# A change to a kernel

A Trainium2 kernel in raw Bass. Each change is traced through the code before it is run; then its result is given, and at the end why.

## The inputs

From the reference program:

~~~python
D_MODEL = 1024
BATCH = 1
SEQ = 512
DEPTH = 2
GRID_W = 64
EPS = 1e-6
A_HEADS = 8
A_KV_HEADS = 2
A_HEAD_DIM = 64
A_GROUP = A_HEADS // A_KV_HEADS
A_BLOCK = 128
ROPE_THETA = 10000.0
ROPE_FREQS = A_HEAD_DIM // 4
DN_HEADS = 8
DN_DK = 64
DN_DV = 64
DN_CONV_W = 5
DN_CHUNK = 64
D_FF = 2816
FFN_CONV_W = 3
N_BRANCH = 2
A_Q = A_HEADS * A_HEAD_DIM
A_KV = A_KV_HEADS * A_HEAD_DIM
DN_QK = DN_HEADS * DN_DK
DN_V = DN_HEADS * DN_DV
SPLIT_SIZES = (A_Q, A_KV, A_KV, DN_QK, DN_QK, DN_V, 2 * DN_HEADS, 2 * DN_HEADS, DN_V, N_BRANCH * D_MODEL)
N_IN = A_Q + 2 * A_KV + 2 * DN_QK + 2 * DN_V + 4 * DN_HEADS + N_BRANCH * D_MODEL
N_MEM = 256
HEAD_DIM = 128
RET_HEADS = D_MODEL // (2 * HEAD_DIM)
RET_DK = HEAD_DIM
RET_DV = HEAD_DIM
RET_CHUNK = 128
ROPE_BASE = 10000.0
HG_HEADS = D_MODEL // (2 * HEAD_DIM)
HG_DK = HEAD_DIM
HG_DV = HEAD_DIM
HG_CHUNK = 64
F_FLOOR = 1e-6
DSA_HEADS = D_MODEL // HEAD_DIM
DSA_HD = HEAD_DIM
DSA_BRANCHES = ((128, 1), (512, 4), (2048, 16))
def setup_inputs(seed=0):
    out = dict(first_inputs(seed))
    for name, value in second_inputs(seed + 1).items():
        if name != "x":
            out[name + "_2"] = value
    return out
def setup_inputs(seed=0):
    import zlib
    import numpy as np
    out = dict(_drawn_inputs(seed))
    spreads = {}
    factors = {'q_norm_g': 8.0,
     'k_norm_g': 8.0,
     'ev_ret_norm_g_2': 7.442,
     'ev_hg_norm_g_2': 7.356,
     'od_q_norm_g_2': 8.0,
     'od_k_norm_g_2': 8.0,
     'xa_norm_g_2': 8.0,
     'xa_mem_norm_g_2': 8.0,
     'xa_q_norm_g_2': 8.0,
     'xa_k_norm_g_2': 8.0,
     'ffn_conv_b_2': 8.0}
    for name, (base, spread) in spreads.items():
        noise = np.random.default_rng([zlib.crc32(name.encode()), seed]).standard_normal(out[name].shape)
        drawn = base * np.exp(spread * noise) if base else spread * noise
        out[name] = jnp.asarray(drawn.astype(out[name].dtype))
    for name, factor in factors.items():
        out[name] = (out[name] * factor).astype(out[name].dtype)
    return out
~~~

## The kernel

This version passes the check below. Parts that the changes do not touch are left out, as marked.

~~~python
from contextlib import ExitStack, contextmanager
import numpy as np
import concourse.bass as bass
from concourse import mybir
P = 128
D_MODEL, SEQ, DEPTH = 1024, 512, 2
KB = D_MODEL // P
NCH = SEQ // P
EPS = 1e-6
A_HEADS, A_KV, A_HD = 8, 2, 64
DN_HEADS, DN_D, DN_CONV_W = 8, 64, 5
D_FF = 2816
# ... lines 13 to 43 left out
def build(nc, w_k8, w_k12, w_k10, xT, memT, par, cst, even, odd, outT, scratch, gate_rows, x_rows):
# ... lines 45 to 48 left out
    with ctx:
# ... lines 50 to 62 left out
        ACT_HI, ACT_LO, H_LO2, H_HI = views(("ACT_HI", 12 * SEQ), ("ACT_LO", 12 * SEQ), ("H_LO2", KB * SEQ),
# ... lines 64 to 79 left out
        FACTORS = sb("FACTORS", [P, SEQ])
# ... lines 81 to 87 left out
        PSUM = ctx.enter_context(nc.psum_tensor("PSUM", [P, 8 * SEQ], F))
# ... lines 89 to 110 left out
        h_hi, h_split = sem("h_hi"), sem("h_split")
# ... lines 112 to 119 left out
        normed, rot_done, qk_ready, factors_ready = sem("normed"), sem("rot_done"), sem("qk_ready"), sem("factors_ready")
# ... lines 121 to 136 left out
        class Need:
            def __init__(self):
                self.seen, self.turn, self.per = {}, None, {}
            def __call__(self, s, n=1):
                k = s.name
                self.seen[k] = self.seen.get(k, 0) + n
                if self.turn is None:
                    return self.seen[k]
                if k not in self.per:
                    raise AssertionError(f"{k} is not counted in this loop")
                return self.turn * self.per[k] + self.seen[k]
            skip = __call__
            @contextmanager
            def loop(self, eng, count, per):
                self.per = {s.name: n for s, n in per.items()}
                start = {k: self.seen.get(k, 0) for k in self.per}
# ... lines 153 to 156 left out
                moved = {k: self.seen.get(k, 0) - start[k] for k in self.per}
                assert moved == self.per, (moved, self.per)
                for k, n in self.per.items():
                    self.seen[k] = start[k] + n * count
                self.per = {}
        taken = {}
        def banks_taken(eng, need, stage):
            for b in range(4):
                eng.wait_ge(bank_free[b], taken[stage][b])
                need.seen[bank_free[b].name] = taken[stage][b]
        need_sp, need_pe, need_act, need_dve, need_pool = (Need() for _ in range(5))
        slot_free = [None] * SLOTS
        def gemm_sp(sp, src, first, slabs, width, halves=False, after=None, begin=None, skipped=0):
            turns, rest = slabs // SLOTS, slabs % SLOTS
            bank = [2 * (s % 2) + 1 if halves else s for s in range(SLOTS)]
            per = 2 if halves else 1
            before = [need_sp.seen.get(bank_full[bank[s]].name, 0) + (s // 2 if halves else 0) for s in range(SLOTS)]
# ... lines 174 to 196 left out
        def gates_sp(sp, first, l):
            base = [need_sp.seen[bank_full[b].name] for b in range(2)]
# ... lines 199 to 221 left out
                slot_free[s] = (bank_full[s % 2], base[s % 2] + (GATES - SLOTS + s) // 2 + 1)
            for b in range(2):
                need_sp.skip(bank_full[b], GATES // 2)
        def split_weights(pool, slabs, width=KB, first=None):
            need = need_pool
            def turn(count, first=None):
                for s in range(count):
                    if first is not None:
                        first(s)
                    raw, hi, lo = (t[s][:, 0:width * P] for t in (SLAB, W_HI, W_LO))
                    value = pool.to_reg(need(slab_in[s], 16))
                    apart(pool)
                    pool.wait_ge(slab_in[s], value)
                    nc.gpsimd.tensor_scalar(hi, raw, 1.0, 0.0, MUL, ADD).then_inc(pool_step, 1)
                    pool.wait_ge(pool_step, need(pool_step))
                    nc.gpsimd.tensor_tensor(lo, raw, hi.bitcast(F), SUB).then_inc(slab_split[s], 1)
            if first is not None:
                turn(SLOTS, first)
                slabs -= SLOTS
            with need.loop(pool, slabs // SLOTS, {slab_in[s]: 16 for s in range(SLOTS)} | {pool_step: SLOTS}):
                turn(SLOTS)
            turn(slabs % SLOTS)
        def whole_slabs(slabs):
            for s in range(SLOTS):
                need_pool.skip(slab_in[s], 16 * (slabs // SLOTS))
        def gemm_pe(pe, slabs, rhs, kb=KB, n=SEQ, halves=False, ready=None, between=None, norm=False, late=False):
            need = need_pe
            base = need.seen.get(ready.name, 0) if ready is not None and not callable(ready) else 0
            def parts_of(s):
                return [(s, 2 * (s % 2), 0, kb // 2), (s, 2 * (s % 2) + 1, kb // 2, kb)] if halves else [(s, s, 0, kb)]
            def opening():
                hi, lo = rhs
                def high(s, k, w, first=False):
                    mm(BANK[s][:, 0:n], tl(w[s], k), hi(k), start=first, stop=False)
                for s in range(2):
                    pe.wait_ge(bank_free[s], need(bank_free[s]))
                    if s == 0:
                        pe.wait_ge(pool_step, 1)
                    else:
                        pe.wait_ge(slab_split[s], need(slab_split[s]))
                    for k in range(kb):
                        pe.wait_ge(h_hi, k + 1)
                        high(s, k, W_HI, k == 0)
                    if s == 0:
                        pe.wait_ge(slab_split[s], need(slab_split[s]))
                    for k in range(kb):
                        high(s, k, W_LO)
                for s in range(2):
                    for k in range(kb):
                        pe.wait_ge(ready, base + k + 1)
                        last = mm(BANK[s][:, 0:n], tl(W_HI[s], k), lo(k), start=False, stop=k == kb - 1)
# ... lines 273 to 276 left out
                for s in range(2, SLOTS):
                    pe.wait_ge(slab_split[s], need(slab_split[s]))
                    pe.wait_ge(bank_free[s], need(bank_free[s]))
                    for k in range(kb):
                        if s == 2 and k == 2:
                            model_rows_pe(pe)
                        high(s, k, W_HI, k == 0)
                        mm(BANK[s][:, 0:n], tl(W_HI[s], k), lo(k), start=False, stop=False)
                        last = mm(BANK[s][:, 0:n], tl(W_LO[s], k), hi(k), start=False, stop=k == kb - 1)
                    last.then_inc(bank_full[s], 1)
                for s in range(SLOTS):
                    need.skip(slab_in[s], 16)
            def staggered():
                head = [(s, 2 * s, 0, kb // 2) if halves else (s, s, 0, kb - 2) for s in range(2)]
                tail = [(s, 2 * s + 1, kb // 2, kb) if halves else (s, s, kb - 2, kb) for s in range(2)]
                return head + tail
            def turn(count, between=None, norm=False, late=False):
                order = (staggered() if late else []) + [part for s in range(2 if late else 0, count) for part in parts_of(s)]
                for s, b, k0, k1 in order:
                    first = 0 if not halves or b % 2 == 0 else kb // 2
                    if k0 == 0:
                        pe.wait_ge(slab_split[s], need(slab_split[s]))
                        need.skip(slab_in[s], 16)
                    if k0 == first:
                        pe.wait_ge(bank_free[b], need(bank_free[b]))
                    out = BANK[b][:, 0:n]
                    final = kb // 2 if halves and b % 2 == 0 else kb
                    for k in range(k0, k1):
                        w_hi, w_lo = (t[s][:, k * P:(k + 1) * P] for t in (W_HI, W_LO))
                        if s == 0 and callable(ready):
                            pe.wait_ge(*ready(k))
                        elif s == 0 and ready is not None:
                            pe.wait_ge(ready, base + k + 1)
                        if s == 0 and norm and k == kb - 1:
                            model_sums_pe(pe)
                        mm(out, w_hi, rhs[0](k), start=k == first, stop=False)
                        mm(out, w_hi, rhs[1](k), start=False, stop=False)
                        last = mm(out, w_lo, rhs[0](k), start=False, stop=k == final - 1)
                    if k1 == final:
                        last.then_inc(bank_full[b], 1)
                    if k1 == kb:
                        if s == 1 and norm:
                            model_rows_pe(pe)
                        if between is not None:
                            between(s)
            per = {bank_free[b]: 2 if halves else 1 for b in range(4)} | {slab_in[s]: 16 for s in range(SLOTS)} | \
                {slab_split[s]: 1 for s in range(SLOTS)}
            whole = slabs // SLOTS
            if between is not None:
                for first in range(0, whole * SLOTS, SLOTS):
                    turn(SLOTS, lambda s: between(first + s), norm and first == 0)
            else:
                if late == "opening":
                    opening()
                    whole -= 1
                elif norm or late or whole == 1:
                    turn(SLOTS, norm=norm, late=late)
# ... lines 334 to 337 left out
                turn(slabs % SLOTS)
            if ready is not None and not callable(ready):
                need.skip(ready, kb)
# ... lines 341 to 346 left out
        def banks_idle(pe, stage):
            taken[stage] = [need_pe.seen[bank_free[b].name] + 1 for b in range(4)]
# ... lines 349 to 352 left out
        def skip_banks(need, turns, banks=(0, 1, 2, 3), n=1):
# ... lines 354 to 373 left out
        def model_act(act, gain, hi, stage=None):
            need = need_act
            added = need.seen.get(squares_added.name, 0)
            if stage is not None:
                nc.scalar.activation(STAT[:, 56:57], eps_col(1.0), ACT.Sqrt)
            for k in range(KB):
                if stage is None and k % 2 == 0:
                    act.wait_ge(gate_in[k // 2], 16)
                if stage is not None:
                    b = k % 4
                    act.wait_ge(bank_free[b], taken[stage][b] - (k < 4))
                    need.seen[bank_free[b].name] = taken[stage][b]
# ... lines 386 to 402 left out
        def model_sums_pe(pe):
# ... lines 404 to 406 left out
            squares_at[len(squares_at)] = need.seen.get(sq_done.name, 0)
# ... lines 408 to 416 left out
        def h_lo_dve(dve, k, lo, hi, x=None):
            dve.wait_ge(h_hi, need_dve(h_hi))
            nc.vector.tensor_tensor(lo(k), x(k) if x else blk(H, k), hi(k).bitcast(F), SUB).then_inc(h_split, 1)
        def model_dve(dve, gain, hi, lo, add=True):
            need = need_dve
            seen = squares_at[norms_seen[0]]
            norms_seen[0] += 1
            def add_square(k):
                dve.wait_ge(sq_done, seen + k)
# ... lines 426 to 428 left out
            for k in range(KB):
# ... lines 430 to 436 left out
                nc.vector.scalar_tensor_tensor(lo(k), xb, G(gain, k), hi(k).bitcast(F), MUL, SUB).then_inc(h_split, 1)
# ... lines 438 to 457 left out
        def tile_of(t):
            return lambda k: blk(t, k)
        SQS = [WORK[:, s * 1024:(s + 1) * 1024] for s in range(2)]
        ROOT = WORK[0:64, 2048:2048 + SEQ]
        def norm_blocks(first, heads, ones, eps, scale=1.0, gain=None, per=1, n=SEQ, src=None, sqs=None, root=None, ready=None,
                        by_head=False, tile=None):
            return dict(first=first, heads=heads, ones=ones, eps=eps, scale=scale, gain=gain, per=per, n=n, src=src,
                        sqs=sqs or SQS, root=ROOT if root is None else root, ready=ready, by_head=by_head, tile=tile)
        def norm_square(c, h, j):
            return c["src"](h) if c["src"] else norm_tile(c, h, j)
        def norm_plan(specs):
            return [(c, i, h) for i, c in enumerate(specs) for h in range(c["heads"])]
        def norm_width(c):
            return 2 if c["ones"] == "half" else 1
        def norm_rows(specs):
            return max(c["heads"] * norm_width(c) for c in specs)
# ... lines 474 to 477 left out
            at = CST["pick2" if w == 2 else "pick1"][0] + (64 - w) - (32 * i + h * w)
            return CONST[:, at:at + 64]
        def rstd_col(specs, i, row, t):
            w = norm_rows(specs)
            return RSTD[:, (t * 2 + i) * w + row:(t * 2 + i) * w + row + 1]
        def norms_act(act, *specs, between=None):
            need = need_act
            between = between or (lambda b: None)
            plan = norm_plan(specs)
            done = need.seen.get(ss_done.name, 0)
            for b, (c, i, h) in enumerate(plan):
                n = c["n"]
                between(b)
                if b >= 2:
                    act.wait_ge(ss_done, done + b - 1)
                for j in range(c["per"]):
                    last = nc.scalar.activation(c["sqs"][b % 2][:, j * n:(j + 1) * n], norm_square(c, h, j), ACT.Square)
                last.then_inc(sq_done, 1)
            between(len(plan))
            act.wait_ge(ss_done, need(ss_done, len(plan)))
            for i, c in enumerate(specs):
                last = nc.scalar.activation(c["root"][32 * i:32 * i + 32, :], BANK[4][32 * i:32 * i + 32, :], ACT.Sqrt, scale=c["scale"],
# ... lines 500 to 506 stand in the diff
            between("first")
            if seed is not None:
                mm(BANK[4][0:64, :], C("ident")[0:64, 0:64], seed, start=True, stop=False, skip_group_check=True)
            for b, (c, i, h) in enumerate(plan):
                n = c["n"]
                between(("square", b))
                pe.wait_ge(sq_done, need(sq_done))
                for j in range(c["per"]):
                    last = mm(BANK[4][0:64, 0:n], norm_pick(c, i, h), c["sqs"][b % 2][:, j * n:(j + 1) * n], start=b == 0 and j == 0 and seed is None,
                              stop=b == len(plan) - 1 and j == c["per"] - 1, skip_group_check=True)
                last.then_inc(ss_done, 1)
            between("sums")
            pe.wait_ge(root_done, need(root_done))
            for t in range(NCH):
                last = mm(BANK[2][:, t * 64:(t + 1) * 64], specs[0]["root"][:, t * P:(t + 1) * P], C("ident")[0:64, 0:64], start=True, stop=True)
            last.then_inc(turned, 1)
            between("turned")
            pe.wait_ge(rstd_ready, need(rstd_ready))
            before = need.seen.get(normed.name, 0)
            for b, (c, i, h) in enumerate(plan):
                if b >= 2:
                    pe.wait_ge(normed, before + b - 1)
                w = norm_width(c)
                rows = P // w
                for t in range(c["n"] // P):
                    for hh in range(w):
# ... lines 533 to 539 stand in the diff
            w = norm_rows(specs)
            dve.wait_ge(turned, need(turned))
            nc.vector.reciprocal(RSTD[:, 0:8 * w].rearrange("p (t i r) -> p t i r", t=NCH, i=2),
                                 BANK[2][:, 0:256].rearrange("p (t i r) -> p t i r", t=NCH, i=2)[:, :, :, 0:w]).then_inc(rstd_ready, 1)
            for b, (c, i, h) in enumerate(plan):
                n = c["n"]
                dve.wait_ge(gain_psum, need(gain_psum))
                if c["ready"]:
                    dve.wait_ge(*c["ready"](h))
                for j in range(c["per"]):
                    x = norm_tile(c, h, j)
                    if c["gain"] is None:
                        last = nc.vector.tensor_tensor(x, x, BANK[gains[b % 2]][:, 0:n], MUL)
                    else:
                        last = nc.vector.scalar_tensor_tensor(x, x, G(c["gain"], h if c["by_head"] else j), BANK[gains[b % 2]][:, 0:n], MUL, MUL)
                last.then_inc(normed, 1)
                if b and between is not None:
                    between(b - 1)
            dve.wait_ge(normed, need(normed, len(plan)))
        def norms_done(act):
            act.wait_ge(normed, need_act.seen[normed.name])
        PROB = [WORK[:, t * SEQ:(t + 1) * SEQ] for t in range(2)]
# ... lines 562 to 688 left out
        def w_in_pe(pe):
            gemm_pe(pe, W_IN_SLABS, h_parts(H_LO2), ready=h_split, norm=True, late="opening" if delta_l[0] == 0 else False)
# ... lines 691 to 736 left out
        def grid_act(act):
# ... lines 738 to 741 left out
            def between(b):
# ... lines 743 to 746 left out
            norms_act(act, *grid_norms(delta_l[0]), between=between)
# ... lines 748 to 774 left out
        def grid_pe(pe):
# ... lines 776 to 818 left out
            def between(place):
# ... lines 820 to 825 left out
            norms_pe(pe, *grid_norms(l), gains=GRID_GAINS, between=between)
# ... lines 827 to 850 left out
            for b in range(2):
                pe.wait_ge(bank_free[b], need.seen[bank_free[b].name] + 1)
        def grid_dve(dve, l):
            need = need_dve
            banks_taken(dve, need, f"grid{l}")
            norms_dve(dve, *grid_norms(l), gains=GRID_GAINS)
# ... lines 857 to 1047 left out
        QUERY_ROWS = FACTORS[0:64, :]
        def y_norm(l):
            return norm_blocks(6, PAIRS, "half", 64 * EPS, 1.0 / DN_D, src=lambda p: BANK[p][:], ready=lambda p: nth("oz", p + 1),
                               sqs=[DX[:, 0:SEQ], DX[:, SEQ:]], root=VTOK[0:64, :])
# ... lines 1052 to 1067 left out
        def delta_act(act):
# ... lines 1069 to 1120 left out
            nc.scalar.activation(QUERY_ROWS, BANK[0][0:64, :], ACT.Copy, scale=DN_D * DN_D * EPS).then_inc(dn["square_roots"], 1)
# ... lines 1122 to 1178 left out
            norms_act(act, y_norm(l))
        def delta_pe(pe):
# ... lines 1181 to 1254 left out
            for p in range(PAIRS):
                last = mm(BANK[0][0:64, :], norm_pick(y_norm(l), 0, p), QUERY_SQ[p], start=p == 0, stop=p == PAIRS - 1)
# ... lines 1257 to 1325 left out
            for g in range(2):
# ... lines 1327 to 1329 left out
                for step in range(NCH):
                    order = [(c, p, d, step if d == 0 else NCH - 1 - step) for c, p, d in chains]
                    if step:
                        for c, p, d, n in order:
                            pe.wait_ge(*nth("s", 12 * g + 4 * (step - 1) + c + 1))
                            mm(BANK[4 + c][:, 0:P], tl(A(10 + p), n), ST_[c], start=True, stop=True).then_inc(dn["ks"], 1)
                        for c, p, d, n in order:
                            mm(tl(BANK[p], n), ST_[c], tl(qdec(p, d), n), start=False, stop=False, skip_group_check=True)
                    for c, p, d, n in order:
                        if step:
                            pe.wait_ge(*nth("r", 12 * g + 4 * (step - 1) + c + 1))
                        elif g:
                            pe.wait_ge(*nth("vz", 16 * (g - 1) + 12 + c + 1))
                        rhs = RR_[c] if step else tl(A(14 + p), n)
                        for hh in range(2):
                            last = mm(BANK[4 + c][:, P + hh * 64:P + hh * 64 + 64], tl(mat(p, d), hh * NCH + n), rhs[:, hh * 64:hh * 64 + 64],
                                      start=True, stop=True)
                        last.then_inc(dn["vn"], 1)
                    for c, p, d, n in order:
                        pe.wait_ge(*nth("vz", 16 * g + 4 * step + c + 1))
                        if step < NCH - 1:
                            mm(BANK[4 + c][:, 2 * P:3 * P], tl(kdec(p, d), n), VN_[c], start=True, stop=True).then_inc(dn["su"], 1)
                    for c, p, d, n in order:
                        for hh in range(2):
# ... lines 1354 to 1360 stand in the diff
                dve.wait_ge(*nth("tok_psum", p + 1))
                by_row = KEY_NORM.rearrange("p (n h) -> p n h", n=NCH)[:, :, 2 * p:2 * p + 2].unsqueeze(3).broadcast_to([P, NCH, 2, 64])
                nc.vector.tensor_tensor(A(14 + p).rearrange("p (n h c) -> p n h c", n=NCH, h=2),
                                        BANK[5 + 2 * (p % 2)].rearrange("p (n h c) -> p n h c", n=NCH, h=2), by_row, MUL
                                        ).then_inc(dn["vtok"], 1)
            def picks(p):
                for hh in range(2):
                    last = nc.vector.tensor_scalar(pick_buffer(p, 1, hh), BASE, half_rows(1, 2 * p + hh), None, MUL)
                last.then_inc(dn["pick_v"], 1)
            values(0)
            dve.wait_ge(*nth("rows", 1))
            picks(0)
            picks(1)
            values(1)
            picks(2)
            picks(3)
            values(2)
            values(3)
            for p in range(PAIRS):
                dve.wait_ge(*nth("kk", p + 1))
                for d in range(2):
                    dve.wait_ge(*nth("scaled", 2 * p + d + 1))
# ... lines 1383 to 1450 left out
            norms_dve(dve, y_norm(l), between=lambda b: h_lo_dve(dve, 4 + b, branch_lo, branch_hi, branch))
# ... lines 1452 to 1484 left out
                pool.wait_ge(gate_out[i], 32 * (delta_l[0] + 1))
            pool.wait_ge(*nth("inv", INVERSE_COLS[0]))
            unit_matrices()
            pool.wait_ge(*nth("gpe", 2 * PAIRS))
            pool.wait_ge(*diag_blocks(1, 0))
            nc.gpsimd.memset(STATES, 0.0).then_inc(dn["zero"], 1)
            for g in range(2):
                for p in (2 * g, 2 * g + 1):
                    key_decays(p)
                for p in (2 * g, 2 * g + 1):
                    query_decays(p)
            pool.wait_ge(attn_gates, delta_l[0] + 1)
            pool.wait_ge(*nth(f"kept{KB - 1}", 1))
            for k in range(0, KB, 2):
                both = slice(k * SEQ, (k + 2) * SEQ)
                last = nc.gpsimd.tensor_tensor(H[:, both], H[:, both], X[:, both], MUL)
            last.then_inc(dn["zero"], 1)
            for p in range(PAIRS):
                pool.wait_ge(*nth("oc", p + 1))
                nc.gpsimd.tensor_tensor(A(6 + p), A(6 + p), A(18 + p), MUL).then_inc(dn["oz"], 1)
        def four(ap):
            return ap.rearrange("p (h n c) -> p h n c", h=2, n=NCH)
        def gates_pe(pe):
            need = need_pe
            taken[f"gates{delta_l[0]}"] = [need.seen[bank_free[b].name] + 1 for b in range(4)]
            gemm_pe(pe, 8, (lambda k: branch_hi(4 + k), lambda k: branch_lo(4 + k)), kb=4, ready=h_split, late=True)
            gemm_pe(pe, 8, (mixed_hi, rhs_of(H_LO)), ready=mixed_split, late=True)
            taken[f"out{delta_l[0]}"] = [need.seen[bank_free[b].name] + 1 for b in range(4)]
        def gates_back_sp(sp, l):
            sp.wait_ge(dn["zero"], 2 * (l + 1))
            if l:
                sp.dma_start(X[:], x_rows).then_inc(x_in, 16)
            else:
                sp.dma_start(X[:].rearrange("p (k n) -> p k n", k=KB), xT.rearrange("(k p) n -> p k n", p=P)).then_inc(x_in, 16)
            sp.wait_ge(dn["o"], 2 * (l + 1))
            for i in range(4):
                sp.wait_ge(gate_out[i], 32 * (l + 1))
            for i in range(4):
                sp.dma_start(A(10 + 2 * i, 2 * SEQ).rearrange("p (j c) -> p j c", j=2),
                             gate_rows[2 * i:2 * i + 2].rearrange("j p c -> p j c")).then_inc(gate_in[i], 16)
        def branch(k):
            return A(k) if k < 4 else A(6 + k - 4)
        def branch_hi(k):
            return blk(H_LO2, k)
        def mixed_hi(k):
            return blk(ACT_HI, 10 + k) if k < 2 else blk(ACT_LO, k - 2)
        def branch_lo(k):
            return blk(ACT_HI, k if k < 4 else 2 + k)
        def mixed_split(k):
            return bank_free[k % 4], taken[f"gates{delta_l[0]}"][k % 4] + 1 + k // 4
        def gates_act(act):
            for k in range(4, KB):
                act.wait_ge(normed, need_act.seen[normed.name] - KB + k + 1)
                h_hi_act(k, branch_hi, branch)
# ... lines 1539 to 1546 left out
        def gates_dve(dve, l):
            need = need_dve
            h_lo_dve(dve, KB - 1, branch_lo, branch_hi, branch)
# ... lines 1550 to 1565 left out
            for b in range(4):
                need.seen[bank_free[b].name] = taken[f"gates{l}"][b] + 2
        GT, UP = [QF, KF], [VF, KTOK]
        VALUES = [BANK[6], BANK[7]]
        def ffn_pe(pe, stage):
            taken[f"up{stage}"] = [need_pe.seen[bank_free[b].name] + 1 for b in range(4)]
            for part, blocks in enumerate(FFN_PARTS):
                lo = H_LO2 if stage[0] == "1" else H_LO
                gemm_pe(pe, 2 * blocks, h_parts(lo), ready=None if part else h_split, norm=not part)
                gemm_pe(pe, KB, (rhs_of(ACT_HI), rhs_of(ACT_LO)), kb=blocks, ready=act_ready, late=True)
            taken[f"ffn{stage}"] = [need_pe.seen[bank_free[b].name] + 1 for b in range(4)]
# ... lines 1577 to 1605 left out
        def ffn_dve(dve, stage, conv, bias, after=None):
# ... lines 1607 to 1613 left out
            for blocks in FFN_PARTS:
                with need.loop(dve, blocks // 2, per) as i:
                    for s in range(2):
# ... lines 1617 to 1643 left out
                        hi, lo = blk(ACT_HI, i * 2 + s), blk(ACT_LO, i * 2 + s)
# ... lines 1645 to 1793 left out
        def even_norms():
            own = dict(sqs=[DX[:, 0:SEQ], DX[:, SEQ:]], root=RT[0:64, 0:SEQ])
            return (norm_blocks(20, EV_HEADS, "ones", 1.0, 1.0 / HD, gain="ret_g", src=lambda h: A(h), by_head=True,
                                ready=lambda h: (mx["xg"], 2 * h + 2), **own),
                    norm_blocks(24, EV_HEADS, "ones", 1.0, 1.0 / HD, gain="hg_g", src=lambda h: A(4 + h), by_head=True,
                                ready=lambda h: (mx["xg"], 2 * h + 1), **own))
# ... lines 1800 to 1822 left out
        def even_pe(pe):
# ... lines 1824 to 1919 left out
                        chunk_states(h - 1)
                        rotate(h)
                    if lv == 2 and h:
                        from_states(h - 1)
                    if lv == ret_at(h, 3):
                        ret_tokens(h)
                    if lv == ret_at(h, 4):
                        ret_scores(h)
                    if lv == 5 and h < EV_HEADS - 1:
                        v_turn(h + 1)
                    if lv == ret_at(h, 6):
                        ret_out(h)
                    if lv == ret_at(h, 7):
                        ret_centre(h)
                    if (h, lv) in KV_AT:
                        kv_slab_pe(pe, 0, KV_AT.index((h, lv)), KV_EVEN)
            h = EV_HEADS - 1
            values(h)
            k_turn(h)
            chunk_states(h)
            kv_slab_pe(pe, 0, 14, KV_EVEN)
            from_states(h)
# ... lines 1942 to 1948 stand in the diff
                act.wait_ge(*at("cumx", h - 1))
            nc.scalar.activation(LN_F, F_GATE, ACT.Ln).then_inc(mx["head_exp"], 1)
        def even_act(act):
            need = need_act
            nc.scalar.activation(STAT[:, 56:57], eps_col(1.0), ACT.Exp)
            banks_taken(act, need, "even")
            def v_copy(h):
                act.wait_ge(*at("hv", h))
                act.wait_ge(*at("f", h))
                nc.scalar.activation(v_tok(h), HT[:], ACT.Copy).then_inc(mx["head_copy"], 1)
            def decay(h, lv):
                act.wait_ge(mx["diff"], (NLV + 1) * h + lv)
                used = NLV * h + lv - 2 if lv > 2 else NLV * h if lv == 1 else 0
                if used > 0:
                    act.wait_ge(mx["qk"], used)
                    act.wait_ge(mx["kl"], used)
                if lv == 2 and h:
                    act.wait_ge(*at("kd", h - 1))
                nc.scalar.activation(EDEC[(lv - 1) % 2], DIFF[(lv - 1) % 2], ACT.Exp).then_inc(mx["e"], 1)
            def total_decay(h):
                act.wait_ge(*at("cumx", h))
                if h >= 2:
# ... lines 1971 to 2022 left out
            norms_act(act, *even_norms())
# ... lines 2024 to 2042 left out
        def even_dve(dve):
            need = need_dve
            for b in range(4):
                need.seen[bank_free[b].name] = taken["even"][b]
# ... lines 2047 to 2099 left out
            for h in range(EV_HEADS):
                diff(h, 1)
                if h:
                    masked(h - 1, NLV)
                for lv in range(1, NLV + 1):
                    diff(h, lv + 1)
                    queries(h, lv)
                    masked(h, lv - 1)
                    if lv == 1 and h:
                        state(h - 1)
                    if lv == ret_at(h, 2):
                        ret_rotate(h)
                    if lv == ret_at(h, 4):
                        ret_masked(h)
                    if lv == ret_at(h, 5):
                        ret_state(h)
                    if lv == 5 and h < EV_HEADS - 1:
                        if h:
                            dve.wait_ge(*at("kd", h - 1))
                        even_gate(dve, h + 1)
                    if lv == 7 and h < EV_HEADS - 1:
                        even_sums(dve, h + 1)
# ... lines 2122 to 2128 stand in the diff
                if h:
                    pool.wait_ge(*at("rsc", h - 1))
                    pool.wait_ge(*at("rqx", h - 1))
                nc.gpsimd.tensor_tensor(QF[:], A(h), E_("cosr", 0, SEQ), MUL)
                nc.gpsimd.tensor_tensor(KF[:], A(4 + h), E_("cosr", 0, SEQ), MUL).then_inc(mx["ret_scaled"], 1)
            def ret_query(h):
                pool.wait_ge(*at("rqk", h))
                nc.gpsimd.tensor_tensor(tiles(QX_R, NCH), tiles(QF[:], NCH), each(E_("xi", h), NCH), MUL).then_inc(mx["ret_scaled"], 1)
            def keys(h, lv):
                b = LEVELS[lv - 1]
                pool.wait_ge(mx["e"], (NLV + 1) * h + lv)
                used = (NLV + 1) * h + lv - 1
                if used > 0:
                    pool.wait_ge(mx["sc"], used)
                if lv == 2 and h:
                    pool.wait_ge(*at("hk", h - 1))
                nc.gpsimd.tensor_tensor(lower_upper(KL[lv % 2], b)[0], lower_upper(HK[h % 2], b)[0], packed(EDEC[(lv - 1) % 2][:, 0:HALF], b),
                                        MUL).then_inc(mx["kl"], 1)
            def key_decay(h):
                pool.wait_ge(mx["e"], (NLV + 1) * (h + 1))
                pool.wait_ge(mx["sc"], (NLV + 1) * h + NLV)
                nc.gpsimd.tensor_tensor(KL[0], HK[h % 2], EDEC[NLV % 2], MUL).then_inc(mx["head_decayed"], 1)
# ... lines 2151 to 2232 left out
        def dsa_act(act):
            need = need_act
            rows_act(act)
            outs = need.seen[o_done.name]
# ... lines 2237 to 2258 left out
            def out_hi(h):
                act.wait_ge(o_done, outs + 3 * h + 3)
                nc.scalar.activation(blk(ACT_HI, h), D_OUT[h % 2][:], ACT.Copy).then_inc(h_hi, 1)
            sums_seen = need.seen[ss_done.name]
# ... lines 2263 to 2296 left out
        def dsa_pe(pe):
            need = need_pe
            rows_pe(pe)
            evacuated = [need.seen[bank_free[k % 4].name] + k // 4 + 2 for k in range(OD_SLABS)]
            keys_ready = need.seen[qk_ready.name]
            written = need.seen[h_split.name] + KB
# ... lines 2303 to 2348 left out
            def values(i):
                h, part = OD_STEPS[i]
                pe.wait_ge(ptc_done, need(ptc_done))
                if part == 0:
                    pe.wait_ge(tok_ready, toks + h + 1)
                    if h >= 2:
                        pe.wait_ge(h_split, written + h - 1)
# ... lines 2356 to 2359 left out
            def between(k):
# ... lines 2361 to 2373 left out
            toks = need.seen[tok_ready.name]
            gemm_pe(pe, OD_SLABS, h_parts(H_LO), ready=h_split, between=between, norm=True)
# ... lines 2376 to 2389 left out
        def dsa_dve(dve):
# ... lines 2391 to 2426 left out
            def out_lo(h):
                dve.wait_ge(h_hi, need(h_hi))
                nc.vector.tensor_tensor(mixed_lo(1)(h), D_OUT[h % 2][:], blk(ACT_HI, h).bitcast(F), SUB).then_inc(h_split, 1)
# ... lines 2430 to 2461 left out
        def mixed(k):
            return A(20 + k)
        def mixed_lo(l):
            return lambda k: blk(H_LO2, k) if l else blk(ACT_LO, 8 + k) if k < 4 else blk(H_LO2, k - 4)
        def x_hi(k):
            return blk(ACT_HI, 8 + k) if k < 4 else blk(ACT_LO, k - 4)
        def x_lo(l):
            return lambda k: blk(ACT_LO, 4 + k) if l or k < 4 else blk(H_LO2, k)
        def attended_lo(k):
            return blk(ACT_HI, 8 + k) if k < 4 else blk(ACT_LO, k - 4)
# ... lines 2472 to 2475 left out
        def attended_lo_part(h, tp):
            return of_pair(ACT_HI, 8 + 2 * h, tp) if h < 2 else of_pair(ACT_LO, 2 * h - 4, tp)
# ... lines 2478 to 2487 left out
        def xa_act(act, l):
# ... lines 2489 to 2492 left out
            model_act(act, f"xa_g{l}", x_hi, f"mixed{l}")
# ... lines 2494 to 2522 left out
            query_roots(0)
            evacuate(5)
            exps(0)
            evacuate(6)
            exps(1)
            evacuate(7)
            for i in range(XA_STEPS):
                act.wait_ge(pt_done, need(pt_done))
                nc.scalar.activation(X_PROBT[i % 2], X_TURNED[i % 2][:], ACT.Copy).then_inc(ptc_done, 1)
                if i + 2 < XA_STEPS:
                    exps(i + 2)
                if i == 0:
                    query_roots(1)
                if i:
                    out_hi(i - 1)
            out_hi(XA_STEPS - 1)
            skip_banks(need, 2)
        def out_pe(pe, l):
            gemm_pe(pe, 8, (rhs_of(ACT_HI), mixed_lo(l)), ready=h_split, late=l == 0)
            taken[f"mixed{l}"] = [need_pe.seen[bank_free[b].name] + 1 for b in range(4)]
        def out_act(act, l):
            for k in range(KB if l == 0 else 0):
# ... lines 2545 to 2551 stand in the diff
            evacuated = [need.seen[bank_free[k % 4].name] + k // 4 + 2 for k in range(KB)]
            need.skip(sq_done, XA_HEADS)
            keys_squared = need.seen[sq_done.name]
            def wait_blocks(*ks):
                for k in ks:
                    pe.wait_ge(bank_free[k % 4], evacuated[k])
            def key_sums():
                pe.wait_ge(sq_done, keys_squared)
                for h in range(XA_HEADS):
                    for j in range(2):
                        last = mm(BANK[4][0:64, 0:N_MEM], head_pick(h), key_squares(h)[:, j * N_MEM:(j + 1) * N_MEM], start=h + j == 0,
                                  stop=h == XA_HEADS - 1 and j == 1)
                last.then_inc(ss_done, 1)
            def key_gains():
                pe.wait_ge(mx["kvc"], 16 * l + 16)
                pe.wait_ge(rstd_ready, need(rstd_ready))
                for h in range(XA_HEADS):
                    for t in range(N_MEM // P):
                        last = mm(tl(BANK[6 + h // 2], 2 * (h % 2) + t), KEY_RSTD[:, 2 * h + t:2 * h + t + 1].broadcast_to([P, P]), C("ident"),
                                  start=True, stop=True)
                    if h % 2:
# ... lines 2573 to 2589 left out
            written = need.seen[h_split.name] + KB
            def values(i):
# ... lines 2592 to 2595 left out
                elif i % 2:
                    pe.wait_ge(h_split, written + 2 * h)
# ... lines 2598 to 2604 left out
            def between(k):
# ... lines 2606 to 2618 left out
            gemm_pe(pe, 8, (x_hi, x_lo(l)), ready=h_split, between=between, norm=True)
# ... lines 2620 to 2636 left out
            gemm_pe(pe, 8, (rhs_of(H_LO2), attended_lo), ready=h_split, late=True)
            taken[f"xa_done{l}"] = [need.seen[bank_free[b].name] + 1 for b in range(4)]
        def xa_dve(dve, l):
# ... lines 2640 to 2664 left out
            def out_lo(i):
# ... lines 2666 to 2668 left out
                if tp:
                    last.then_inc(h_split, 2)
# ... lines 2671 to 2704 left out
        def _(pe):
# ... lines 2706 to 2713 left out
            for l in range(DEPTH):
                if l == 0:
                    gemm_pe(pe, 12, h_parts(H_LO), ready=h_split, norm=True)
                    mem_sums_pe(pe)
                    gemm_pe(pe, 4, h_parts(H_LO))
                    mem_rows_pe(pe, 0, KV_EVEN)
                    gemm_pe(pe, 16, h_parts(H_LO))
# ... lines 2721 to 2727 left out
        def _(act):
            act.wait_ge(x_in, 16)
            for l in range(DEPTH):
                model_act(act, f"mix_g{l}", tile_of(H_HI), "ffn10" if l else None)
# ... lines 2732 to 2746 left out
                model_act(act, f"ffn_g{l}", tile_of(H_HI), f"out{l}")
                ffn_act(act, f"1{l}", f"fconv{l}", None)
            for l in range(DEPTH):
                model_act(act, f"mix2_g{l}", tile_of(H_HI), "ffn20" if l else "ffn11")
# ... lines 2751 to 2766 left out
                model_act(act, f"ffn2_g{l}", tile_of(H_HI), f"xa_done{l}")
                ffn_act(act, f"2{l}", f"gconv{l}", f"gbias{l}")
        @block.vector
        def _(dve):
# ... lines 2771 to 2773 left out
            def next_mix(n):
                hi, lo = tile_of(H_HI), tile_of(H_LO2 if n < DEPTH else H_LO)
# ... lines 2776 to 2778 left out
            for l in range(DEPTH):
# ... lines 2780 to 2786 left out
                model_dve(dve, f"ffn_g{l}", tile_of(H_HI), tile_of(H_LO2))
                ffn_dve(dve, f"1{l}", f"fconv{l}", None, lambda: next_mix(l + 1))
            for l in range(DEPTH):
# ... lines 2790 to 2810 left out
                model_dve(dve, f"ffn2_g{l}", tile_of(H_HI), tile_of(H_LO))
                ffn_dve(dve, f"2{l}", f"gconv{l}", f"gbias{l}", None if l else lambda: next_mix(DEPTH + 1))
        @block.gpsimd
        def _(pool):
            need = need_pool
            def hold_opening(s):
                if s == 2:
                    pool.wait_ge(h_split, KB)
# ... lines 2819 to 2840 left out
        def _(sp):
# ... lines 2842 to 2865 left out
            for n, products in enumerate(layers):
                od_first = at
                for slabs, halves in products:
                    if slabs == 0:
                        kv_sp(sp, at, n - 2)
                        at += 2 * KB
                    elif slabs == 16:
# ... lines 2873 to 2876 left out
                    else:
                        gemm_sp(sp, w_k8, at, slabs, 4 if halves else KB, False, (lambda: gates_back_sp(sp, n)) if halves else
                                (lambda: mem_sp(sp, mem_again if n == 3 else mem_in)) if n >= 2 and slabs == (32, OD_SLABS)[n - 2] and at == od_first else None, opening_sp, 4 if halves else 0)
                    at += slabs
# ... lines 2881 to 2968 left out
        both = np.arange(2 * FB).reshape(2, FB).T.reshape(-1)
# ... lines 2970 to 2992 left out
        both = np.arange(2 * FB).reshape(2, FB).T.reshape(-1)
# ... lines 2994 to 3028 left out
~~~

## The check

Each version is built for the chip and then run in the instruction-level simulator with its race detector on. The run must end, and the outputs must be finite and agree with the reference within bounds. A version can fail by a data race, a semaphore race, a deadlock, NaN or inf, wrong values, a read of memory that it has not written, or a refusal by the build. The simulator fills memory that was never written with NaN and refuses most reads of bytes that still belong to an earlier tile.

## Change 1, to the kernel above

~~~diff
--- before.py
+++ after.py
@@ -500,7 +500,7 @@
                                             bias=eps_col(c["eps"])[32 * i:32 * i + 32, :])
             last.then_inc(root_done, 1)
             need.skip(normed, len(plan))
-        def norms_pe(pe, *specs, gains=(0, 1), between=None, seed=None):
+        def norms_pe(pe, *specs, gains=(0, 1), between=None, seed=None, last_bank_later=False):
             need = need_pe
             plan = norm_plan(specs)
             between = between or (lambda place: None)
@@ -533,7 +533,7 @@
                         last = mm(BANK[gains[b % 2]][hh * rows:(hh + 1) * rows, t * P:(t + 1) * P],
                                   rstd_col(specs, i, h * w + hh, t).broadcast_to([P, rows]), C("ident"), start=True, stop=True)
                 last.then_inc(gain_psum, 1)
-            pe.wait_ge(normed, need(normed, len(plan)))
+            pe.wait_ge(normed, need(normed, len(plan)) - last_bank_later)
         def norms_dve(dve, *specs, gains=(0, 1), between=None):
             need = need_dve
             plan = norm_plan(specs)
@@ -1354,7 +1354,7 @@
                             last = mm(tl(BANK[p], n)[64 * hh:64 * hh + 64, :], VN_[c][:, hh * 64:hh * 64 + 64],
                                       tl(qkd(p, d), hh * NCH + n), start=False, stop=True, skip_group_check=True)
                 last.then_inc(dn["o"], 1)
-            norms_pe(pe, y_norm(l), seed=QUERY_ROWS)
+            norms_pe(pe, y_norm(l), seed=QUERY_ROWS, last_bank_later=True)
         def delta_dve(dve, l):
             need = need_dve
             def values(p):
@@ -1942,7 +1942,7 @@
             def between(place):
                 if place == "first":
                     kv_slab_pe(pe, 0, 15, KV_EVEN)
-            norms_pe(pe, *even_norms(), between=between)
+            norms_pe(pe, *even_norms(), between=between, last_bank_later=True)
         def even_log_f(act, h):
             act.wait_ge(*at("f", h))
             if h:
@@ -2122,7 +2122,8 @@
             h = EV_HEADS - 1
             masked(h, NLV)
             state(h)
-            norms_dve(dve, *even_norms())
+            low_behind = {0: 0, 4: 1}
+            norms_dve(dve, *even_norms(), between=lambda b: b in low_behind and h_lo_dve(dve, low_behind[b], mixed_lo(0), tile_of(ACT_HI), mixed))
         def even_pool(pool):
             need = need_pool
             def ret_cos(h):
@@ -2545,7 +2546,7 @@
                 act.wait_ge(normed, need_act.seen[normed.name] - KB + k + 1)
                 h_hi_act(k, tile_of(ACT_HI), mixed)
         def out_dve(dve, l):
-            for k in range(KB if l == 0 else 0):
+            for k in range(2, KB if l == 0 else 0):
                 h_lo_dve(dve, k, mixed_lo(l), tile_of(ACT_HI), mixed)
         def xa_pe(pe, l):
             need = need_pe
~~~

### Trace

1. The diff, hunk by hunk.
- `norms_pe` gains a flag `last_bank_later=False`.
- Its closing wait becomes `need(normed, len(plan)) - last_bank_later`. The counter still advances by the full length, and the awaited value drops by 1. Semaphore `normed`, gain banks 0 and 1.
- `delta_pe` passes True for `y_norm(l)`.
- `even_pe` passes True for `even_norms()`.
- `even_dve` puts `h_lo_dve` for k=0 and k=1 inside `norms_dve`. It touches `ACT_HI` blocks 0 and 1, `ACT_LO` blocks 8 and 9, `h_hi` and `h_split`.
- `out_dve` starts its loop at 2 when l is 0.

2. Wait value. `pe.wait_ge(normed, need(...) - True)` is integer arithmetic, so the value is one lower. `seen` still moves by `len(plan)`, so later uses such as `before = need.seen.get(normed.name, 0)` keep their base. The counts stay consistent.

3. What the dropped increment covered. Block b's gain is written to `BANK[gains[b % 2]]` with gains (0, 1). DVE reads it in the multiply that ends with `last.then_inc(normed, 1)`. With four blocks in `y_norm` (`first=6`, PAIRS, A(6) to A(9)), block 3 reads bank 1. PE now leaves `norms_pe` at three increments: blocks 0, 1 and 2 are done, block 3 perhaps not. Bank 0's last reader is block 2, so bank 0 is free. Bank 1 is not covered by this wait.

4. Even case, DVE side. `even_norms` has 4 + 4 = 8 blocks. `between(b - 1)` runs after block b. Key 0 fires after block 1 and gives the first `h_split` of this stage. Key 4 fires after block 5 and gives the second. `out_dve` then issues k=2 to 7 after `norms_dve` has waited for all eight `normed`. The total is 2 + 6 = 8, as before.

5. Even case, PE side. `out_pe` calls `gemm_pe(pe, 8, ..., ready=h_split, late=l == 0)` with kb=8. `staggered()` gives head parts (0, 0, 0, 6) and (1, 1, 0, 6).
- Slab 0 waits `base + 1` up to `base + 6`.
- `base + 3` comes from k=2, issued after `dve.wait_ge(normed, need(normed, len(plan)))`, so block 7 has read bank 1 by then.
- Slab 1 therefore writes bank 1 safely. Slab 0 writes bank 0 from `base + 1` on, and block 6, bank 0's last reader, is covered by seven `normed`.

The even bank question closes on that `base + 3` wait.

6. Could the earlier low parts wait on a high part that never comes? The h_hi for k=0 is made by ACT in `out_act` after `act.wait_ge(normed, seen - KB + k + 1)`, which is one increment for k=0. DVE has made two when it waits. For k=1 ACT needs two, and DVE has made six. `norms_act` itself only skips `normed`. Lines 2024 to 2042 between the two are left out; nothing printed forms a cycle. Inputs are `mixed(0)` = A(20) and `mixed(1)` = A(21), normalised at blocks 0 and 1, before use. The last readers of `ACT_LO` blocks 8 and 9 are not traced here, so that part is not decided.

7. Delta case: what runs next on PE? `gates_pe` begins with `gemm_pe(pe, 8, (branch_hi(4 + k), branch_lo(4 + k)), kb=4, ready=h_split, late=True)`. `whole` is 2, and the first turn takes `late=True`. With kb=4 the head is (0, bank 0, 0, 2) and (1, bank 1, 0, 2).
- Slab 0, k=0 waits `h_split` at `base + 1`; k=1 waits `base + 2`.
- Slab 1 then opens bank 1 with `start=True` at k=0. The `ready` waits are under `if s == 0`, so slab 1 adds none.

8. Which DVE work does `base + 2` prove? DVE order in `norms_dve` with `between=lambda b: h_lo_dve(dve, 4 + b, ...)`:
- block 0
- block 1, then low part 4, `base + 1`
- block 2, then low part 5, `base + 2`
- block 3, the read of bank 1, then low part 6, `base + 3`
- `gates_dve`: low part 7, `base + 4`

So `base + 2` precedes block 3. The base cannot be off: four parts must end exactly at `base + 4` for the last k. The later waits of 3 and 4 belong to the tail parts, issued after slab 1's head has already written bank 1.

9. Do slab 1's other waits cover block 3?
- `pe.wait_ge(bank_free[1], need(bank_free[1]))` asks for `seen + 1`. `grid_pe` already ends with `pe.wait_ge(bank_free[b], need.seen[...] + 1)` for banks 0 and 1. That is the evacuation before delta, and it says nothing of the gain read. `mixed_split` puts the first evacuation of this gemm at `taken + 1`, one beyond it.
- `slab_split[1]` comes from Pool, whose printed waits are `slab_in` and `pool_step`. Pool's last delta step, `oz` for p=3, is a condition for block 3 and is not after it. The body of `apart(pool)` is left out, and nothing printed ties it to `normed`.

The old full wait was the edge. Without it, PE's write of bank 1 and DVE's read in block 3 are unordered.

10. Is the overlap real as well as formal? After `base + 2` PE needs only k=1's three slab 0 matmuls before slab 1 starts, while DVE starts the 512-column multiply of block 3. Both touch bank 1 on all partitions. The Trainium skill's PSUM page says a TensorE write with a VectorE read in one bank and quadrant raises a collision, and that the hardware does not arbitrate. Semaphores are therefore the only protection, and this one is gone.

11. Weighing. The even path closes through `h_split` at `base + 3`. The delta path, reached earlier in layer 0, does not close: kb=4 makes the head only two blocks long, so its last wait falls before block 3. No printed count predicts a hang. The forecast is a data race on PSUM bank 1 between the first gates matmul of slab 1 and the DVE gain multiply of `y_norm` block 3. The remaining doubt is a left-out Pool wait.

Verdict before the run: it fails with a data race (chance of passing: 10 in 100).

### Result

The version failed with a data race.

~~~text
PsumBankConflict: PSUM bank conflict (core 0): PE WRITE(PSUM) and the earlier DVE READ(PSUM) both use PSUM bank 1, partitions 0-31, and nothing orders them: the earlier instruction is DVE instruction #515 and engine PE is only synchronized with DVE instructions through #514.
Prior Instruction I-18264 : DVE TensorTensor wait:S[dn_oz]>=4 out=[dt.float32@ARENA_set+4608:[[20480, 128], [1, 512]]] in=[dt.float32@ARENA_set+4608:[[20480, 128], [1, 512]], dt.float32@PSUM_set+512:[[4096, 128], [1, 512]]] op=AluOpType.mult  update:S[normed]++1
Current Instruction I-2478 :  PE Matmult wait:S[bank_free1]>=15 out=[dt.float32@PSUM_set+512:[[4096, 128], [1, 512]]] in=[dt.float32r@H_LO2_set+2048:[[4096, 128], [1, 512]], dt.float32r@W_HI1_set:[[1536, 128], [1, 128]]] start_tensor_calc=True stop_tensor_calc=False tile_size=(128, 128) tile_position=(0, 0) 
~~~

## Trying a fix

Steps 8 and 9 found this. PE's matmul waiting `bank_free1` >= 15 opens bank 1 while ordered only through DVE #514; DVE #515, waiting `dn_oz` >= 4, is block 3's gain multiply. PE needs the fourth `normed` before slab 1's head, leaving slab 0 its early start.

~~~diff
--- before.py
+++ after.py
@@ -245,5 +245,5 @@
             for s in range(SLOTS):
                 need_pool.skip(slab_in[s], 16 * (slabs // SLOTS))
-        def gemm_pe(pe, slabs, rhs, kb=KB, n=SEQ, halves=False, ready=None, between=None, norm=False, late=False):
+        def gemm_pe(pe, slabs, rhs, kb=KB, n=SEQ, halves=False, ready=None, between=None, norm=False, late=False, gains_left=False):
             need = need_pe
             base = need.seen.get(ready.name, 0) if ready is not None and not callable(ready) else 0
@@ -299,4 +299,6 @@
                         need.skip(slab_in[s], 16)
                     if k0 == first:
+                        if gains_left and late and b == 1:
+                            pe.wait_ge(normed, need.seen[normed.name])
                         pe.wait_ge(bank_free[b], need(bank_free[b]))
                     out = BANK[b][:, 0:n]
@@ -1508,5 +1510,5 @@
             need = need_pe
             taken[f"gates{delta_l[0]}"] = [need.seen[bank_free[b].name] + 1 for b in range(4)]
-            gemm_pe(pe, 8, (lambda k: branch_hi(4 + k), lambda k: branch_lo(4 + k)), kb=4, ready=h_split, late=True)
+            gemm_pe(pe, 8, (lambda k: branch_hi(4 + k), lambda k: branch_lo(4 + k)), kb=4, ready=h_split, late=True, gains_left=True)
             gemm_pe(pe, 8, (mixed_hi, rhs_of(H_LO)), ready=mixed_split, late=True)
             taken[f"out{delta_l[0]}"] = [need.seen[bank_free[b].name] + 1 for b in range(4)]
~~~

`need.seen` already holds the full `normed` count, so the new wait orders block 3's read before slab 1 opens bank 1. Block 3 needs its gain and `oz`, both independent of the gates matmuls, so no cycle appears. The even path is already ordered by `base + 3`. What remains is a fault hidden behind the first: an untraced reader of `ACT_LO` blocks 8 and 9, or a left-out ACT wait in the even stage. A pass is the likelier outcome. Chance of passing: 82 in 100.

The patched version passed the check.

The pass confirms that waiting for the full `normed` count before slab 1 opens bank 1 removes the reported conflict; the patched version was not run on a chip. The patch cures the fault. It gives up only the overlap of slab 1's head with block 3, and slab 0's head keeps its early start. The even hunks passed along with the rest and were not tested alone, so they are not proven separately.

## Why change 1 failed

The deciding rule stands in the Trainium skill's PSUM page: a TensorE write and a VectorE read in one bank and quadrant must be ordered. Before the change, PE's closing wait in `norms_pe` for all `len(plan)` increments of `normed` gave that order. The page says that the chip does not arbitrate, raises `PSUM_COLLISION` and mostly returns wrong data to the reader, so a chip would be exposed when the two overlap. Not run on a chip.

The trace in hindsight. The forecast was right. Step 8 decided it, and step 9 ruled out the `bank_free` wait; both hold. The result settles step 9's doubt about left-out Pool lines: none of them ordered PE behind the read. Step 6 left the last readers of `ACT_LO` blocks 8 and 9 and the left-out ACT lines open; the patched version keeps the even hunks, and in the simulator neither failed. Step 5's closing of the even bank question agrees with that pass.

To carry over. When a closing wait on the reader of a PSUM bank is weakened, take the next matmul group that writes that bank, at its real `kb`, and check that some wait before its first write there comes after the reader's last read. A staggered head at `kb` = 8 can cover a read that one at `kb` = 4 does not.
